# A change to a kernel

A Trainium2 kernel in raw Bass. Each change is traced through the code before it is run; then its result is given, and at the end why.

## The inputs

From the reference program:

~~~python
D_MODEL = 1024
BATCH = 1
SEQ = 1024
DEPTH = 2
NORM_EPS = 1e-6
D_FF = 4 * D_MODEL
QBLK = 128
NEG_INF = -1e30
FORCE_SCORE = 1e4
NUM_BUCKETS = 32
MAX_DISTANCE = 1024
LRU_WIDTH = D_MODEL // 2
LRU_BLOCKS = 8
LRU_BLOCK_DIM = LRU_WIDTH // LRU_BLOCKS
CONV_WIDTH = 4
LRU_C = 8.0
MLA_HEADS = 8
MLA_NOPE = 64
MLA_ROPE = 32
MLA_QK = MLA_NOPE + MLA_ROPE
MLA_V = 64
MLA_Q_RANK = 384
MLA_KV_RANK = 256
ROPE_THETA = 10000.0
HY_SPLITS = (LRU_WIDTH, LRU_WIDTH, MLA_Q_RANK, MLA_KV_RANK, MLA_ROPE)
HY_IN = sum(HY_SPLITS)
HY_OUT = LRU_WIDTH + MLA_HEADS * MLA_V
NSA_HEADS = 16
NSA_GROUPS = 2
NSA_HPG = NSA_HEADS // NSA_GROUPS
NSA_DK = 64
NSA_DV = 64
NSA_KV = NSA_GROUPS * NSA_DK
CMP_BLOCK = 32
CMP_STRIDE = 16
CMP_HIDDEN = 256
SLC_BLOCK = 64
SLC_TOPN = 8
WINDOW = 512
NSA_SPLITS = (NSA_HEADS * NSA_DK,) + (NSA_KV,) * 6 + (3 * NSA_HEADS,)
NSA_IN = sum(NSA_SPLITS)
NSA_OUT = NSA_HEADS * NSA_DV
N_EVEN = (DEPTH + 1) // 2
N_ODD = DEPTH // 2
~~~

The reference program's inputs, by name, type and shape:

~~~text
x: float32 [1, 1024, 1024]
rel_bias: float32 [32, 16]
norm_mix: float32 [2, 1024]
norm_mlp: float32 [2, 1024]
mlp_w1: float32 [2, 1024, 4096]
mlp_w2: float32 [2, 4096, 1024]
hy_w_in: float32 [1, 1024, 1696]
lru_conv_w: float32 [1, 4, 512]
lru_conv_b: float32 [1, 512]
lru_wa: float32 [1, 8, 64, 64]
lru_ba: float32 [1, 8, 64]
lru_wx: float32 [1, 8, 64, 64]
lru_bx: float32 [1, 8, 64]
lru_lambda: float32 [1, 512]
mla_q_norm: float32 [1, 384]
mla_kv_norm: float32 [1, 256]
mla_w_uq: float32 [1, 384, 768]
mla_w_ukv: float32 [1, 256, 1024]
mla_qn_q: float32 [1, 96]
mla_qn_k: float32 [1, 96]
hy_w_out: float32 [1, 1024, 1024]
nsa_w_in: float32 [1, 1024, 1840]
nsa_cmp_pos_k: float32 [1, 32, 64]
nsa_cmp_w1_k: float32 [1, 2048, 256]
nsa_cmp_w2_k: float32 [1, 256, 64]
nsa_cmp_pos_v: float32 [1, 32, 64]
nsa_cmp_w1_v: float32 [1, 2048, 256]
nsa_cmp_w2_v: float32 [1, 256, 64]
nsa_q_norm: float32 [1, 64]
nsa_k_norm: float32 [1, 3, 64]
nsa_w_out: float32 [1, 1024, 1024]
~~~

## The kernel

This version passes the check below. Parts that the changes do not touch are left out, as marked.

~~~python
from contextlib import ExitStack
import concourse.bass as bass
from concourse import mybir
F32 = mybir.dt.float32
F32R = mybir.dt.float32r
ALU = mybir.AluOpType
ACT = mybir.ActivationFunctionType
AX = mybir.AxisListType.X
P = 128
S = 1024
D = 1024
NT = S // P
# ... lines 13 to 50 left out
N_UP = 14
N_DOWN = 14
N_W = N_UP + N_DOWN
SUB_ORDER = (11, 12, 0, 1, 2, 3, 4, 5, 6, 7, 8, 9, 10, 13)
B11, B12, B21, B22 = range(4)
# ... lines 56 to 64 left out
def build_program(nc, xT, pieces, cst, sel, prm, gatew, relx, onehot, w1c, w2c, blkind, out):
    ctx = ExitStack()
    with ctx:
# ... lines 68 to 73 left out
        def at(name, word, shape, dt=F32):
            return nc.alloc_sbuf_tensor_at(name, shape, dt, offset=base + 4 * word)
# ... lines 76 to 128 left out
        RING = [A0 + 8192 + 1024 * i for i in range(4)] + [G0 + 1024 * i for i in range(3)]
        RH = [at("RH%d" % i, o, [P, HALF], F32R) for i, o in enumerate(RING)]
        RL = [at("RL%d" % i, o + HALF, [P, HALF], F32R) for i, o in enumerate(RING)]
# ... lines 132 to 224 left out
        hid_d = dram("hid_d", [N_UP, P, 7, HALF])
# ... lines 226 to 263 left out
            def __init__(self, sem, base):
                self.sem, self.base = sem, base
            def at(self, n):
                return self.sem, self.base + n
        s_raw = Again(l_cv, 12)
        s_shi = Again(l_conv, 4)
        s_slo = Again(l_gate, 8)
        u_add = Again(l_sig, 8)
        u_hi = Again(l_tanh, 4)
        u_lod = Again(l_exp, 4)
        u_lop = Again(l_ix, 4)
        f_up = Again(l_aa, 4)
        f_copy = Again(l_t2, 4)
        f_hid = Again(l_mult, 4)
        f_relu = Again(l_b, 8)
        sq21 = Again(l_scan, 4)
        f_dn = Again(l_done, 4)
        f_ev = Again(m_g, 5)
        f_res = Again(m_hi, 5)
        q_hi = Again(m_lo, 5)
        q_lo = Again(m_rs, 1)
        s_spill = Again(x_in[1], 16)
        f_back = Again(x_in[2], 16)
        p_out = Again(x_in[3], 16)
        p_in = Again(x_in[4], 16)
        u_in = [Again(oh_in, 32), Again(gw_in, 16)]
        f_out = [Again(cst_in, 16), Again(ones_ok, 1)]
        q_in = [Again(b_ready, 7), Again(b_evac, 7)]
        out_done = sem("out_done")
        w_in, t4_in, ki_in = sem("cmp_w_in"), sem("cmp_T4_in"), sem("block_rows_in")
        c_tp, c_mm, c_gelu, c_out, c_sm, c_sd, c_gate = (
            sem("cmp_" + x) for x in "TP mm gelu out small sd gate".split())
        gd_in = sem("gains_in")
        k_sc, k_tr, k_hi, k_lo, k_cp, k_zero = (sem("nsa_k_" + x) for x in "scaled tr hi lo copied zero".split())
        q_zero = sem("q_rows_zero")
        cb_in = sem("cb_in")
        t_st, t_tr, t_hi, t_lo = (sem("q_" + x) for x in "staged T hi lo".split())
        t_sv = [sem("q_saved0"), sem("q_saved1")]
        e_qk, e_add, e_max, e_sub, e_exp, e_norm, e_acc, e_gated, e_tp, e_tpev, e_pv, e_o = (
            sem("c_" + x) for x in "qk add max sub exp norm acc gated tp tpev pv o".split())
        i_tp, i_tpev, i_mm, i_dve, i_mtr, i_mtrev, i_sv = (
            sem("imp_" + x) for x in "tp tpev mm dve mtr mtrev saved".split())
        a_in = [sem("head_q_in0"), sem("head_q_in1")]
        r_in = [sem("head_bias_in0"), sem("head_bias_in1")]
        x_qk, x_max, x_exp, x_ri, x_nm, x_t, x_cpa, x_cpv, x_pv, x_ev = (
            sem("attn_" + x) for x in "qk max exp rinv gated T copy_act copy_dve pv out".split())
        block = ctx.enter_context(nc.Block())
        MLP_UNITS = 2
        T0, T1 = slice(0, HALF), slice(HALF, S)
        U_SIDE = (((U_hi[:, 0:4, T0]), (U_lo[:, 0:4, T0])), (SH[0], SL[0]), (SH[1], SL[1]),
                  (U_hi[:, 4:8, T0], U_lo[:, 4:8, T0]), (SH[2], SL[2]), (U_hi[:, 0:4, T1], U_lo[:, 0:4, T1]),
                  (U_hi[:, 4:8, T1], U_lo[:, 4:8, T1]))
        def sub_tile(b, i):
            if b == 2:
                c, t = ((0, T1), (1, T1), (2, T1), (3, T1), (6, T0), (7, T0), (4, T1))[i]
                return U_hi[:, c, t], U_lo[:, c, t]
            if i in (0, 1, 6):
                c = (2 * i if i < 2 else 4) + b
                return U_hi[:, c, T0], U_lo[:, c, T0]
            k, c = (i - 2) // 2, (i - 2) % 2 * 2 + b
            return SH[k][:, c, :], SL[k][:, c, :]
        def sub_raw(q, i):
            if q < 2:
                return HO[1 - q][:, i, :]
            if q % 2 == 0:
                return RHA[:, i, :] if i < 4 else RHB[:, i - 4, :]
            if i == 0:
                return RHC[:]
            return (U_rawh, U_raw)[(i - 1) // 3][:, 5 + (i - 1) % 3, T1]
        def sub_no(L, q, i):
            return 98 * L + (2 * i + q + 1 if q < 2 else 7 * q + i + 1)
        def sub_free(L, q, i):
            if q < 2:
                return f_up.at(7 * (14 * L + 13) + (1, 1, 2, 2, 3, 3, 4)[i])
            if q == 2:
                return f_up.at(7 * (14 * L + 14))
            return f_dn.at(14 * (14 * L + 2 * ((q - 3) // 2) + 1) + 2 * i + 2)
        def ring_free(L, n, i):
            if n == 0:
                return p_out.at(128 * L + 64 * (i // 4 + 1))
# ... lines 344 to 352 stand in the diff
            if n < N_UP:
                return RAW8[n % 2][:, q // 2 * 4:q // 2 * 4 + 4, q % 2 * P:(q % 2 + 1) * P]
            return RAW[n % 2][:, q, :].rearrange("p (k c) -> p k c", k=2)
        def ring(t, n):
            return t[:].rearrange("p (k c) -> p k c", k=4 if n < N_UP else 2)
        def units_in(L, n):
            return 16 * (14 * L + n // 2 + 1) + 16 * sum(m >= N_UP and m % 2 == n % 2 for m in range(n + 1)) + 16 * 7 * L
        def dram_piece(p):
            return p if p < P_IN1 else p - 4 + MLP_PIECES
        U_BANKS = ((4, 5, 6), (0, 1, 2))
        PROD_BANK = (0, 2, 0, 1, 0, 2, 0)
        D_BANKS = ((2, 3), (0, 1))
        def down_bank(d, i):
            return (D_BANKS[d % 2], (4, 5), (6, 7))[PROD_BANK[i]]
        EV = ((1, 2), (3, 4), (5, 6), (7, 7), (8, 9), (10, 10), (11, 11))
        def index(k, half):
            return 2 * k - 1 + half
        def out_bank(n):
            return n % 8 if n % 8 < 4 else 4 + n % 2
        def bank_user(n):
            return max(m for m in range(-1, n) if m < 0 or out_bank(m) == out_bank(n))
        Z1_BANKS = (0, 1, 2, 4, 5, 6, 7)
        def word(i):
            return i % 4
        def alone(eng):
            eng.sem_inc(waited, 1)
        cos = cs[:, C_ROPE:C_ROPE + 128].rearrange("p (t d) -> p t d", t=NT)
        sin = cs[:, C_ROPE + 128:C_ROPE + 256].rearrange("p (t d) -> p t d", t=NT)
        M_ORDER = (7, 6, 5, 4, 3, 2, 1, 0)
        M_STEP = MH // 2 * NT
        M_ALL = 2 * M_STEP
        M_PREP = ((4, 5), (6,), (7, 0), (1,), (2,), (3,), (), ())
        M_FIRST = (4, 5, 6, 7, 0, 1, 2, 3)
        K_ORDER = (2, 3, 4, 5, 0, 1, 6, 7)
        M_EDGE = [[f(k for k in range(NT) if M_ORDER[k] // 4 == b) for f in (min, max)] for b in range(2)]
        def m_unit(U):
            return U // (2 * NT) * 2 + U % 2, M_ORDER[U // 2 % NT]
        def m_halves(U):
            n = m_unit(U)[1] + 1
            return [(j, 4 * j, min(n, 4 * j + 4)) for j in range(1 + (n > 4))]
        def m_prep_of(s):
            return [(s // NT + 1, j) for j in M_PREP[s % NT] if s // NT + 1 < MH // 2]
        M_SEQ = [("head", 0, j) for j in M_FIRST]
        for s_ in range(M_STEP):
            M_SEQ += [("prob", 2 * s_, j) for j, _, _ in m_halves(2 * s_)]
            M_SEQ += [("head", *x) for x in m_prep_of(s_)]
            M_SEQ += [("prob", 2 * s_ + 1, j) for j, _, _ in m_halves(2 * s_ + 1)]
        M_NO = {x: n for n, x in enumerate(M_SEQ)}
        M_BY = [x[1] % 2 if x[0] == "prob" else x[2] % 2 if x[1] or x[2] < 4 else 0 for x in M_SEQ]
        def m_copied(n):
            return (a_cpa, a_cpv)[M_BY[n]], sum(b == M_BY[n] for b in M_BY[:n + 1])
        def m_last(U):
            return M_NO["prob", U, m_halves(U)[-1][0]]
        SEL, WIN = 0, 1
        STEPS = [x for k in range(NT) for x in ((SEL, NT - 1 - k), (WIN, NT - 1 - k))]
        N_S = len(STEPS)
        N_U = 2 * N_S
        N_STEP = NH // 2 * N_S
        N_ALL = 2 * N_STEP
        def unit(U):
            br, i = STEPS[U // 2 % N_S]
            k0 = 0 if br == SEL else max(i - WB, 0)
            return U // N_U * 2 + U % 2, br, i, k0, i + 1 - k0
        def first_col(nb):
            return P if nb == 5 else 0
        def cmax(hd):
            return sums[:, 8 * (hd % 2):8 * (hd % 2) + 8]
        def high(hd):
            return (QHH2, QHH)[hd // 2 % 2][:, hd % 2]
        def low_mask(hd):
            return (QLM2, QLM)[hd // 2 % 2][:, hd % 2]
        def out_T(b):
            t = ps[:, b, P - 1:P]
            return bass.AP(t.tensor, t.offset, [list(t.ap[0]), [P, 4], [-1, P]])
        def turned_q(rows):
            t = ps[0:rows, 0, P - 1:P]
            return bass.AP(t.tensor, t.offset, [list(t.ap[0]), [P, NT], [-1, P]])
        def mixed(c):
            return ZQ[:, :, c * P:(c + 1) * P]
        def max_on_pool(hd):
            return hd % 2 == 1
        def chunks(U, par=None):
            return sum(1 + (unit(V)[4] > 4) for V in range(U) if par is None or V % 2 == par)
# ... lines 436 to 445 left out
        def mlp_pe(pe, first_units, mm3, piece_read, pieces_read_now, sum_squares, spread, p0, layer):
# ... lines 447 to 481 left out
            def fast_up(u):
                gu = N_UP * layer + u
                for i in range(7):
# ... lines 485 to 502 left out
                    for k in range(4):
                        w = slice(k * P, (k + 1) * P)
                        last = mm3(ps[:, b, :], RH[i][:, w], RL[i][:, w], U_SIDE[i][0][:, k, :], U_SIDE[i][1][:, k, :],
                                   k == 0 and i in (0, 1, 3), k == 3, i not in (0, 1, 3))
                    last.then_inc(f_up.sem, 1)
            def fast_down(d):
                gd, n = N_DOWN * layer + d, N_UP + d
                for i in range(7):
# ... lines 511 to 523 left out
                    for m in range(2):
                        if i in (2, 4, 5, 6):
                            pe.wait_ge(*f_ev.at(11 * gd + EV[(0, 2, 1, 4)[(2, 4, 5, 6).index(i)]][m]))
                        for k in range(2):
                            w = slice(k * 256 + m * P, k * 256 + (m + 1) * P)
                            a_hi, a_lo = sub_tile((d // 2 * 2 + k) % 3, i)
                            last = mm3(ps[:, down_bank(d, i)[m], :], RH[i][:, w], RL[i][:, w], a_hi, a_lo,
# ... lines 531 to 542 left out
            for u in range(N_UP):
                fast_up(u)
            for d in range(N_DOWN):
                fast_down(d)
            pe.wait_ge(*f_ev.at(11 * N_DOWN * (layer + 1)))
            down(0, 0)
            down(1, 1)
        def mlp_act(act, layer):
# ... lines 551 to 566 left out
            def unit_high(n, i):
                w = N_W * L + n
# ... lines 569 to 573 left out
                src = ring(RT[i], n) if i in (1, 2) else quarter(n, (B11, None, None, B21, B12, B22, B11)[i])
                A(ring(RH[i], n), src, ACT.Copy).then_inc(u_hi.sem, 1)
            def put_aside(u, j):
                gu = N_UP * L + u
# ... lines 578 to 581 left out
            def hidden_last(u):
                gu = N_UP * L + u
# ... lines 584 to 612 left out
            for u in range(N_UP):
                for i in range(7):
# ... lines 615 to 619 left out
                    if u == N_UP - 1:
# ... lines 621 to 623 left out
            for d in range(N_DOWN - 1):
                for i in range(7):
                    unit_high(N_UP + d + 1, i)
                    if d + 2 < N_DOWN:
# ... lines 628 to 635 left out
        def mlp_dve(dve, sum_first, norm_steps, layer):
# ... lines 637 to 639 left out
            def comb_sum(j):
                A11, A12, A21, A22 = H[:, 0:4, T0], H[:, 4:8, T0], H[:, 0:4, T1], H[:, 4:8, T1]
                o, x, y, op = ((A22, A21, A22, ALU.add), (A21, A11, A21, ALU.subtract), (A11, A22, A11, ALU.subtract),
                               (A12, A12, A11, ALU.subtract))[j]
# ... lines 644 to 647 left out
            def comb_low(j):
# ... lines 649 to 651 left out
                V_.tensor_tensor(lo, src, hi.bitcast(F32), ALU.subtract).then_inc(s_slo.sem, 1)
            def unit_low(n, i):
                w = N_W * L + n
                dve.wait_ge(*u_hi.at(7 * w + i + 1))
                if i == 2:
                    dve.wait_ge(*u_add.at(4 * w + 4))
                src = ring(RT[i], n) if i in (1, 2) else quarter(n, (B11, None, None, B21, B12)[i])
                V_.tensor_tensor(ring(RL[i], n), src, ring(RH[i], n).bitcast(F32),
                                 ALU.subtract).then_inc(u_lod.sem, 1)
            def hidden_out(u, j):
                gu = N_UP * L + u
# ... lines 663 to 670 left out
                dve.wait_ge(*f_hid.at(10 * gu + 2 * j + 1))
                V_.scalar_tensor_tensor(o, o, 0.0, o, ALU.max, ALU.mult).then_inc(f_hid.sem, 1)
            def hidden_sums(u):
                gu = N_UP * L + u
                t = [HO[u % 2][:, i, :] for i in range(7)]
                dve.wait_ge(*sq21.at(gu + 1))
                dve.wait_ge(*f_hid.at(10 * gu + 6))
                V_.tensor_tensor(t[1], H21[:], t[6], ALU.add).then_inc(f_hid.sem, 1)
                V_.tensor_tensor(t[4], t[0], H21[:], ALU.subtract).then_inc(f_hid.sem, 1)
                dve.wait_ge(*f_hid.at(10 * gu + 7))
                V_.tensor_tensor(t[2], t[1], t[0], ALU.subtract).then_inc(f_hid.sem, 1)
                dve.wait_ge(*f_hid.at(10 * gu + 9))
                V_.tensor_tensor(t[5], t[3], t[2], ALU.subtract).then_inc(f_hid.sem, 1)
            def sub_low(q, i):
                dve.wait_ge(*q_hi.at(sub_no(L, q, i)))
                hi, lo = sub_tile(q % 3, i)
                V_.tensor_tensor(lo, sub_raw(q, i), hi.bitcast(F32), ALU.subtract).then_inc(q_lo.sem, 1)
            def collect(d, i):
                gd = N_DOWN * L + d
                c0, c1 = (4 if i in (1, 2, 4, 5) else 0) + 2 * (d % 2), T1 if i in (1, 4, 6) else T0
                b = down_bank(d, i)
                first = d == 0 and i in (0, 1, 2, 6)
                if i in (0, 1, 2, 4):
                    for m in range(2):
                        o = H[:, c0 + m, c1]
                        dve.wait_ge(*f_dn.at(14 * gd + 2 * i + m + 1))
                        if i == 4:
                            dve.wait_ge(*f_ev.at(11 * gd + EV[1][m]))
                        elif d >= 2:
                            dve.wait_ge(*f_ev.at(11 * (gd - 2) + EV[(3, 4, 5)[i]][m]))
                        if first:
                            V_.tensor_copy(o, ps[:, b[m], :]).then_inc(f_ev.sem, 1)
                        else:
                            V_.tensor_tensor(o, o, ps[:, b[m], :], ALU.add).then_inc(f_ev.sem, 1)
                    return
                o = H[:, c0:c0 + 2, c1]
                dve.wait_ge(*f_dn.at(14 * gd + 2 * i + 2))
                if i < 6:
                    dve.wait_ge(*f_ev.at(11 * gd + (2 if i == 3 else 6)))
                elif d >= 2:
                    dve.wait_ge(*f_ev.at(11 * (gd - 2) + 11))
                if first:
                    V_.tensor_copy(o, ps[:, b[0]:b[0] + 2, :]).then_inc(f_ev.sem, 1)
                else:
                    V_.tensor_tensor(o, o, ps[:, b[0]:b[0] + 2, :], ALU.add).then_inc(f_ev.sem, 1)
            def add_residual(j):
                c = (0, 1, 4, 5)[j]
                dve.wait_ge(*f_back.at(96 * L + (64 if j < 2 else 96)))
                dve.wait_ge(*f_ev.at(11 * (14 * L + 2 * j + 1)))
                V_.tensor_tensor(H[:, c, :], H[:, c, :], RES[j % 2][:], ALU.add).then_inc(f_res.sem, 1)
            def hidden(s, m):
                dve.wait_ge(hh, 8 * L + 4 * s + m + 1)
                V_.tensor_tensor(hid_lo[s][:, m, :], PHR[s][:, m, :], hid_hi[s][:, m, :].bitcast(F32), ALU.subtract
                                 ).then_inc(hl, 1)
            comb_sum(0)
            comb_sum(1)
            comb_sum(2)
            comb_low(0)
            comb_sum(3)
            comb_low(1)
            for i in range(5):
                unit_low(0, i)
            comb_low(2)
            comb_low(3)
            for u in range(N_UP):
                unit_low(u + 1, 0)
                if u:
                    hidden_sums(u - 1)
                if u == N_UP - 1:
                    for i in range(2):
                        sub_low(0, i)
                        sub_low(1, i)
                unit_low(u + 1, 1)
                if u == N_UP - 1:
                    for i in range(2, 4):
                        sub_low(0, i)
                        sub_low(1, i)
                unit_low(u + 1, 2)
                if u == N_UP - 1:
                    for i in range(4, 7):
# ... lines 751 to 759 stand in the diff
                    if d == 0 and i == 1:
                        hidden_sums(N_UP - 1)
                        dve.wait_ge(*stored(L, 13))
                    if d == 1 and i == 0:
                        dve.wait_ge(*f_back.at(96 * L + 64))
# ... lines 765 to 771 stand in the diff
                    if i == 3 and d in (1, 3, 5, 7):
                        add_residual(d // 2)
                    if d == N_DOWN - 1 and i in (4, 5):
                        hidden(0, 2 * (i - 4))
                        hidden(0, 2 * (i - 4) + 1)
                if d + 2 < N_DOWN:
                    sub_low(d + 2, 6)
            for m in range(4):
                hidden(1, m)
            def add_one(n, s, dc):
                cols = slice(s * HALF, (s + 1) * HALF)
                dve.wait_ge(dn_ready, (n + n0) * 8 + dc + 2)
                dve.wait_ge(dn_free, (n + n0) * 8 + dc + 4)
                V_.tensor_tensor(H[:, dc, cols], H[:, dc, cols], ps[:, 4 + dc % 4, :], ALU.add
                                 ).then_inc(dn_free, 1)
            def add(n, s, sum_first=None):
                for dc in range(KC):
                    add_one(n, s, dc)
                    if sum_first and dc:
                        sum_first(2, dc - 1)
            dve.wait_ge(*f_ev.at(11 * N_DOWN * (L + 1)))
            add(MLP_UNITS - 2, 0, None if layer else sum_first)
            if layer:
                add(MLP_UNITS - 1, 1)
            else:
                norm_steps(2, G_MIX1, lambda dc: add_one(MLP_UNITS - 1, 1, dc))
        def mlp_pool(pool, split_one, layer):
            G_ = nc.gpsimd
            L = layer
            def unit_sums(n):
                w = N_W * L + n
                R = [quarter(n, k) for k in range(4)]
                pool.wait_ge(*u_in[n % 2].at(units_in(L, n)))
                pool.wait_ge(*ring_free(L, n, 1))
                G_.tensor_tensor(ring(RT[1], n), R[B12], R[B11], ALU.subtract).then_inc(u_add.sem, 1)
                pool.wait_ge(*u_add.at(4 * w + 1))
                G_.tensor_tensor(R[B12], R[B22], R[B12], ALU.subtract).then_inc(u_add.sem, 1)
                pool.wait_ge(*u_add.at(4 * w + 2))
# ... lines 810 to 826 stand in the diff
                pool.wait_ge(split_hi, p0 + 2 + j + 4)
                G_.tensor_tensor(U_lo[:, 4 * j:4 * j + 4, T1], U_raw[:, 4 * j:4 * j + 4, T1],
                                 U_hi[:, 4 * j:4 * j + 4, T1].bitcast(F32), ALU.subtract).then_inc(ready, 1)
        def mlp_sp(sp, load, layer):
            L = layer
            p0 = (P_MLP0, P_MLP1)[L]
            dma = nc.sync.dma_start
            def spill(half, c):
                cols = (T0, T1)[half]
                sp.wait_ge(o_added, 16 * L + 8 * half + c + 1)
                dma(hm_d[:, c, cols], H[:, c, cols]).then_inc(s_spill.sem, 16)
            def load_plain(j):
                sp.wait_ge(used, p0 + j - 3)
# ... lines 840 to 847 stand in the diff
                d = n - N_UP
                for k in range(2):
                    src = pieces[M_PIECE[L] + 5 + 2 * SUB_ORDER[d // 2 * 2 + k]].rearrange("p (q j c) -> p q j c", q=4, j=2)
                    dma(RAW[n % 2][:, :, k * 256:(k + 1) * 256], src[:, :, d % 2, :]).then_inc(u_in[n % 2].sem, 16)
            def store_plain(s, m):
                sp.wait_ge(sq_ok, (s + MLP_UNITS * L) * 4 + m + 1)
                dma(hp_d[s, :, m, :], PH[s][m][:]).then_inc(p_out.sem, 16)
            def store_hidden(u):
                sp.wait_ge(*f_hid.at(10 * (14 * L + u) + 10))
                dma(hid_d[u], HO[u % 2][:]).then_inc(f_out[u % 2].sem, 16)
            def load_sub(q):
                src = hid_d[SUB_ORDER[q]]
                sp.wait_ge(*stored(L, SUB_ORDER[q]))
                if q >= 4:
                    sp.wait_ge(*q_lo.at(sub_no(L, q - 2, 6)))
                else:
                    sp.wait_ge(*f_up.at(7 * (14 * L + 14)))
                if q % 2 == 0:
                    dma(RHA[:], src[:, 0:4, :]).then_inc(q_in[0].sem, 16)
                    dma(RHB[:], src[:, 4:7, :]).then_inc(q_in[0].sem, 16)
                else:
                    dma(RHC[:], src[:, 0, :]).then_inc(q_in[1].sem, 16)
                    dma(U_rawh[:, 5:8, T1], src[:, 1:4, :]).then_inc(q_in[1].sem, 16)
                    dma(U_raw[:, 5:8, T1], src[:, 4:7, :]).then_inc(q_in[1].sem, 16)
            def load_residual(j):
                if j >= 2:
                    sp.wait_ge(*f_res.at(4 * L + j - 1))
                dma(RES[j % 2][:], hm_d[:, (0, 1, 4, 5)[j], :]).then_inc(f_back.sem, 16)
            for c in range(KC):
                spill(0, c)
            sp.wait_ge(*s_spill.at(128 * (2 * L + 1)))
            spill(1, 0)
            spill(1, 1)
            load_plain(0)
            spill(1, 2)
            spill(1, 3)
            load_plain(1)
            for c in range(4, KC):
                spill(1, c)
            sp.wait_ge(x_lo, KC + L * KC)
            load_unit(0)
            for m in range(4):
                store_plain(0, m)
            sp.wait_ge(*p_out.at(128 * L + 64))
            for m in range(4):
                store_plain(1, m)
            sp.wait_ge(used, p0 + 2)
            load_unit(1)
            for u in range(N_UP):
                load_unit(u + 2)
                if u and u - 1 < 11:
                    store_hidden(u - 1)
            load_sub(2)
            load_sub(3)
            store_hidden(13)
            load_unit(N_UP + 2)
            sp.wait_ge(*q_lo.at(sub_no(L, 1, 6)))
            sp.wait_ge(*stored(L, 13))
            for c in (2, 6):
                dma(H[:, c:c + 2, :], hm_d[:, c:c + 2, :]).then_inc(f_back.sem, 16)
            load_residual(0)
            load_residual(1)
            for d in range(N_DOWN):
                if d and N_UP + d + 2 < N_W:
                    load_unit(N_UP + d + 2)
                if d == 3:
                    load_residual(2)
                if d == 5:
                    load_residual(3)
                if d + 4 < N_DOWN:
                    load_sub(d + 4)
            sp.wait_ge(*q_lo.at(98 * (L + 1)))
            sp.wait_ge(*f_dn.at(14 * (14 * L + 12)))
            for j in range(2):
                dma(U_raw[:, 4 * j:4 * j + 4, T1], pieces[M_PIECE[L] + 1 + 2 * j].rearrange("p (c n) -> p c n", c=4)).then_inc(p_in.sem, 16)
            sp.wait_ge(*p_out.at(128 * (L + 1)))
            for s in range(2):
                dma(PHR[s][:], hp_d[s]).then_inc(p_in.sem, 16)
        SP_COUNT = 27
        Z0 = 28
        ZE = 28
        def z0_freed(n):
            c, half = n // 2, n % 2
            if c < 4:
                return z_scaled, n + 1
            if c < 10:
                return z_evac, 2 * (c - 4) + half + 1
            return z_evac, 12 + 4 * (c - 10) + half + 1
        Z1_UNITS = 30
        N_SQ1 = 3 * NT
        XL0 = KC
        HD0 = 3 * NT
        @block.sync
        def _(sp):
            def load(t, p):
                if isinstance(t, int) and 4 * t + p < 4:
                    pass
                else:
                    sp.wait_ge(used, t * 4 + (p - 3))
                nc.sync.dma_start(W_raw[:, p % 4, :], pieces[t * 4 + dram_piece(p), :, :]).then_inc(loaded[p % 4], 16)
            for p, piece in enumerate((0, 1, 4, 5, 6, 2, 3, 7, 8, 9, 10, 11)):
                if p >= 4:
                    sp.wait_ge(used, p - 3)
                if p == 1:
                    for k in (2, 3, 4):
                        c0, c1 = X_PARTS[k]
                        if k < 4:
                            sp.wait_ge(x_in[k - 2], 16)
                        nc.sync.dma_start(H[:, c0:c1, :], xT[:, c0:c1, :]).then_inc(x_in[k], 16)
                    nc.sync.dma_start(oh[:], onehot[:, :]).then_inc(oh_in, 16)
                    nc.sync.dma_start(rel[:], relx[:, :]).then_inc(oh_in, 16)
                    nc.sync.dma_start(cs[:], cst[:, :]).then_inc(cst_in, 16)
                    nc.sync.dma_start(gains[0:DK, :], prm[0:DK, G_Q1:G_Q1 + 4]).then_inc(gd_in, 16)
                    nc.sync.dma_start(gains[DK:P, :], prm[0:DK, G_Q1:G_Q1 + 4]).then_inc(gd_in, 16)
                    nc.sync.dma_start(gw[:], gatew[:, :, :, :]).then_inc(gw_in, 16)
                    for k in (2, 4):
                        sp.wait_ge(x_in[k], 16)
                nc.sync.dma_start(W_raw[:, p % 4, :], pieces[piece, :, :]).then_inc(loaded[p % 4], 16)
            sp.wait_ge(a_pv, M_STEP)
            sp.wait_ge(a_max, M_ALL)
            for p in (12, 13):
                load(0, p)
            mlp_sp(sp, load, 0)
            sp.wait_ge(hl, 2 + 8)
            sp.wait_ge(*u_lod.at(5 * N_W))
            sp.wait_ge(*u_lop.at(2 * N_W))
            sp.wait_ge(*f_res.at(4))
            with sp.Fori(0, 2) as t:
                for j in range(4):
                    load(t, P_IN1 + j)
            nc.sync.dma_start(cs[:, C_REV:C_ROPE + 256], sel[:, :]).then_inc(const_in, 16)
            nc.sync.dma_start(blk_d[:, :, :], blkind[:, :, :]).then_inc(ki_in, 16)
            def load_w1(kv):
                sp.wait_ge(used, P_KC1 + 1 + kv)
                for k in range(2 * kv, 2 * kv + 2):
                    nc.sync.dma_start(W1C[k][:], w1c[:, kv, 8 * (k % 2):8 * (k % 2) + 8, :]).then_inc(w_in, 16)
            load_w1(0)
            sp.wait_ge(z_evac, 2 * NT + 4 + ZE)
            sp.wait_ge(h_red, 2 * NT + HD0)
            for kv in range(2):
                for g in range(NG):
                    rows = slice(DK * g, DK * (g + 1))
                    j = 2 * (1 - kv) + g
                    nc.sync.dma_start(T4[0:DK, j, :], KCV[rows, kv, :]).then_inc(t4_in, 16)
                    nc.sync.dma_start(T4[DK:P, j, 0:S - 1], KCV[rows, kv, 1:S]).then_inc(t4_in, 16)
            sp.wait_ge(w_in, 32)
            load_w1(1)
            sp.wait_ge(w_in, 64)
            sp.wait_ge(c_tp, 2)
            nc.sync.dma_start(W2C[:], w2c[:, :, :, :]).then_inc(w_in, 16)
            sp.wait_ge(z_evac, Z1_UNITS + ZE)
            sp.wait_ge(b_out, 48)
            for b in range(P // 16):
                src = ec_d[0:1, 0:1, b:b + 1]
                nc.sync.dma_start(CB[16 * b:16 * b + 16].rearrange("p g h n -> p (g h) n")[:, :, 0:63],
                                  bass.AP(src.tensor, src.offset, [[70, 16], [1120, NH], [1, 63]])).then_inc(cb_in, 16)
            sp.wait_ge(k_lo, 4)
            sp.wait_ge(ki_in, 16)
            nc.sync.dma_start(KS2[DK:DK + NSEL, :, :].bitcast(F32), blk_d[:, :, :]).then_inc(ki_in, 16)
            sp.wait_ge(c_out, 1)
            def load_bias(hd):
                k = hd // 2 % 2
                if hd >= 4:
                    sp.wait_ge(x_max, (hd // 2 - 1) * N_U)
                src = es_d[hd:hd + 1, :]
                src = bass.AP(src.tensor, src.offset, [[1, P], [1, S]])
                nc.sync.dma_start((RSB, RSB2)[k][:, hd % 2, :], src).then_inc(r_in[k], 16)
                src = ew_d[hd:hd + 1, :]
                src = bass.AP(src.tensor, src.offset, [[1, P], [1, RW]])
                nc.sync.dma_start(RWB[:, hd % 4, :], src).then_inc(r_in[k], 16)
            def load_q(hd):
                k = hd // 2 % 2
                if hd >= 4:
                    sp.wait_ge(x_qk, (hd // 2 - 1) * N_U)
                nc.sync.dma_start(high(hd)[0:DK].bitcast(F32), qh_d[hd]).then_inc(a_in[k], 16)
                nc.sync.dma_start(high(hd)[DK:P].bitcast(F32), qh_d[hd]).then_inc(a_in[k], 16)
                nc.sync.dma_start(low_mask(hd)[0:DK].bitcast(F32), ql_d[hd]).then_inc(a_in[k], 16)
                nc.sync.dma_start(low_mask(hd)[DK:DK + NSEL].bitcast(F32), mk_d[hd // HPG]).then_inc(a_in[k], 16)
            def save_mask(g):
                sp.wait_ge(i_mtrev, g + 1)
                nc.sync.dma_start(mk_d[g], MT16[g][:]).then_inc(i_sv, 16)
            load_bias(0)
            load_bias(1)
            for hd in range(NH):
                sp.wait_ge(t_hi, hd + 1)
                nc.sync.dma_start(qh_d[hd], QHH[0:DK, hd % 2, :].bitcast(F32)).then_inc(t_sv[hd % 2], 16)
                sp.wait_ge(t_lo, hd + 1)
                nc.sync.dma_start(ql_d[hd], QLM[0:DK, hd % 2, :].bitcast(F32)).then_inc(t_sv[hd % 2], 16)
                if hd == 13:
                    save_mask(0)
                    sp.wait_ge(i_sv, 16)
                    for k in range(2):
                        sp.wait_ge(t_sv[k], 32 * 6)
                    sp.wait_ge(k_zero, 2)
                    load_q(0)
                    load_q(1)
            sp.wait_ge(e_qk, NH)
            for k in range(2):
                sp.wait_ge(t_sv[k], 32 * (NH // 2))
            load_q(2)
            load_q(3)
            sp.wait_ge(e_add, NH)
            load_bias(2)
            load_bias(3)
            save_mask(1)
            sp.wait_ge(i_sv, 32)
            for p in range(P_OUT1, P_OUT1 + 2):
                load(0, p)
            for hd in range(4, NH):
# ... lines 1057 to 1064 left out
        def _(pool):
# ... lines 1066 to 1072 left out
            def split_low(t, p):
                k = p % 4
                pool.wait_ge(split_hi, t * 4 + (p + 4))
                nc.gpsimd.tensor_tensor(W_lo[:, k, :], W_raw[:, k, :], W_hi[:, k, :].bitcast(F32), ALU.subtract
# ... lines 1077 to 1099 left out
            for k in range(4):
# ... lines 1101 to 1103 left out
                m = nc.gpsimd.tensor_tensor(W_lo[:, 0, cols], W_raw[:, 0, cols], W_hi[:, 0, cols].bitcast(F32), ALU.subtract)
# ... lines 1105 to 1134 left out
            for U in range(M_ALL):
# ... lines 1136 to 1142 left out
                if U == 4 * NT + 1:
                    pool.wait_ge(split_hi, P_OUT0 + 4)
                    nc.gpsimd.tensor_tensor(W_lo[:, P_OUT0 % 4, :], W_raw[:, P_OUT0 % 4, :], W_hi0[:].bitcast(F32), ALU.subtract
# ... lines 1146 to 1195 left out
            def below_max(hd):
                pool.wait_ge(e_max, hd + 1)
                p = PC[hd % 5][:]
                nc.gpsimd.tensor_tensor(p, p, cmax(hd).unsqueeze(2).to_broadcast([P, NT, NCMP]), ALU.subtract).then_inc(e_sub, 1)
# ... lines 1200 to 2189 left out
        def _(dve):
# ... lines 2191 to 2216 left out
            def low(k, half, c):
                q, cols = index(k, half), slice(half * HALF, (half + 1) * HALF)
                dve.wait_ge(n_hi, KC * q + c + 1)
                V_.tensor_tensor(U_lo[:, c, cols], NU[1][:, c % 2, :] if k == 2 else H[:, c, cols], U_hi[:, c, cols].bitcast(F32),
                                 ALU.subtract).then_inc(n_lo, 1)
# ... lines 2222 to 2304 left out
            for c in range(KC):
                dve.wait_ge(n_hi, c + 1)
                V_.scalar_tensor_tensor(U_lo[:, c, :], H[:, c, :], pr[:, G_MIX0 + c:G_MIX0 + c + 1],
                                        U_hi[:, c, :].bitcast(F32), ALU.mult, ALU.subtract).then_inc(n_lo, 1)
# ... lines 2309 to 2393 left out
            for c in range(KVC):
                dve.wait_ge(m_hi, c + 1)
                V_.tensor_tensor(kvl_lo[:, c, :], kvlat[:, c, :], kvl_hi[:, c, :].bitcast(F32), ALU.subtract
# ... lines 2397 to 2420 left out
            V_.tensor_tensor(k1, k1, t2, ALU.subtract).then_inc(m_krope, 1)
# ... lines 2422 to 2426 left out
            for c in range(QRC):
                dve.wait_ge(m_hi, KVC + c + 1)
                V_.tensor_tensor(ql_lo[:, c, :], qlat[:, c, :], ql_hi[:, c, :].bitcast(F32), ALU.subtract
# ... lines 2430 to 2449 left out
            def q_finish(k, part):
# ... lines 2451 to 2478 left out
                else:
                    dve.wait_ge(q_nrm, 8 * k + 6)
                    V_.tensor_tensor(X1, X1, t2, ALU.subtract).then_inc(q_nrm, 1)
# ... lines 2482 to 2522 left out
            def mix_low(c):
                dve.wait_ge(x_hi, K_ORDER.index(c) + 1)
                V_.tensor_tensor(U_lo2[:, c - 6, :] if c >= 6 else U_lo[:, c, :], lr[:, c, :] if c < 4 else MIX[:, c - 4, :], U_hi[:, c, :].bitcast(F32),
                                 ALU.subtract).then_inc(x_lo, 1)
            def weight_low(j):
                k, cols = (P_OUT0 + 1) % 4, slice(j * HALF, (j + 1) * HALF)
                dve.wait_ge(split_hi, P_OUT0 + 5)
                m = V_.tensor_tensor(W_lo[:, k, cols], W_raw[:, k, cols], W_hi[:, k, cols].bitcast(F32), ALU.subtract)
# ... lines 2531 to 2622 left out
            def key_low(n):
# ... lines 2624 to 2627 left out
                V_.scalar_tensor_tensor(stack[DK:P, g, cols], ps[DK:P, 4 + n % 4, :], gains[DK:P, 2 + j:3 + j],
                                        hi[DK:P, g, cols].bitcast(F32), ALU.mult, ALU.subtract).then_inc(k_lo, 1)
            def q_low(hd):
# ... lines 2631 to 2634 left out
                V_.scalar_tensor_tensor(QLM[0:DK, hd % 2, :].rearrange("p (t n) -> p t n", t=NT), turned_q(DK), q_gain8[0:DK],
                                        QHH[0:DK, hd % 2, :].rearrange("p (t n) -> p t n", t=NT).bitcast(F32),
                                        ALU.mult, ALU.subtract).then_inc(t_lo, 1)
# ... lines 2638 to 2665 left out
            V_.scalar_tensor_tensor(CKS[DK:P, :, 0:NCMP], ps[DK:P, 6, 0:P].rearrange("p (g n) -> p g n", g=NG)[:, :, 0:NCMP],
                                    gains[DK:P, 1:2], CK2[DK:P, :, 0:NCMP].bitcast(F32), ALU.mult, ALU.subtract
                                    ).then_inc(k_lo, 1)
            def cmp_bias(hd):
# ... lines 2670 to 2681 left out
                V_.scalar_tensor_tensor(p, bank(2, 2).rearrange("p (t n) -> p t n", t=NT)[:, :, g * DK:g * DK + NCMP], -1.0, cb,
                                        ALU.mult, ALU.subtract).then_inc(e_add, 1)
# ... lines 2684 to 2771 left out
            for c in range(KC):
                dve.wait_ge(x_hi, c + 1 + XL0)
                V_.tensor_tensor(U_lo[:, c, :].rearrange("p (t n) -> p t n", t=NT), mixed(c),
                                 U_hi[:, c, :].rearrange("p (t n) -> p t n", t=NT).bitcast(F32), ALU.subtract).then_inc(x_lo, 1)
# ... lines 2776 to 2894 left out
~~~

## The check

Each version is built for the chip and then run in the instruction-level simulator with its race detector on. The run must end, and the outputs must be finite and agree with the reference within bounds. A version can fail by a data race, a semaphore race, a deadlock, NaN or inf, wrong values, a read of memory that it has not written, or a refusal by the build. The simulator fills memory that was never written with NaN and refuses most reads of bytes that still belong to an earlier tile.

## Change 1, to the kernel above

~~~diff
--- before.py
+++ after.py
@@ -344,9 +344,14 @@
             if n <= N_UP:
                 return f_up.at(7 * (14 * L + n - 1) + i + 1)
             return f_dn.at(14 * (14 * L + n - 15) + 2 * i + 2)
+        def n_low(n):
+            return 5 if n < N_UP else 3
+        def low_sum(L, n):
+            return sum(n_low(m) for m in range(N_W)) * L + sum(n_low(m) for m in range(n))
         def unit_ready(L, n, i):
             w = N_W * L + n
-            return u_lod.at(5 * w + i + 1) if i < 5 else u_lop.at(2 * w + i - 4)
+            x = n_low(n)
+            return u_lod.at(low_sum(L, n) + i + 1) if i < x else u_lop.at(7 * w - low_sum(L, n) + i + 1 - x)
         def stored(L, u):
             return f_out[u % 2].at(16 * (6 * L + (5 if u == 13 else u // 2) + 1))
         def quarter(n, q):
@@ -751,9 +756,11 @@
                         sub_low(0, i)
                         sub_low(1, i)
                 hidden_out(u, 0)
-                unit_low(u + 1, 3)
+                if u + 1 < N_UP:
+                    unit_low(u + 1, 3)
                 hidden_out(u, 1)
-                unit_low(u + 1, 4)
+                if u + 1 < N_UP:
+                    unit_low(u + 1, 4)
                 hidden_out(u, 2)
             for d in range(N_DOWN):
                 for i in range(7):
@@ -765,7 +772,7 @@
                     if d in (2, 4, 6, 8) and i == 0:
                         dve.wait_ge(*f_res.at(4 * L + d // 2))
                     collect(d, i)
-                    if 1 <= i <= 5 and d + 1 < N_DOWN:
+                    if 1 <= i <= 3 and d + 1 < N_DOWN:
                         unit_low(N_UP + d + 1, i - 1)
                     if i and d + 2 < N_DOWN:
                         sub_low(d + 2, i - 1)
@@ -810,17 +817,17 @@
                 pool.wait_ge(*ring_free(L, n, 2))
                 G_.tensor_tensor(ring(RT[2], n), R[B12], R[B11], ALU.add).then_inc(u_add.sem, 1)
                 pool.wait_ge(*u_add.at(4 * w + 3))
-                pool.wait_ge(*u_lod.at(5 * w + 1))
+                pool.wait_ge(*u_lod.at(low_sum(L, n) + 1))
                 G_.tensor_tensor(R[B11], R[B21], ring(RT[2], n), ALU.subtract).then_inc(u_add.sem, 1)
                 pool.wait_ge(*u_add.at(4 * w + 4))
             def unit_low(n, i):
                 w = N_W * L + n
                 pool.wait_ge(*u_hi.at(7 * w + i + 1))
-                G_.tensor_tensor(ring(RL[i], n), quarter(n, (B22, B11)[i - 5]), ring(RH[i], n).bitcast(F32), ALU.subtract
+                G_.tensor_tensor(ring(RL[i], n), quarter(n, (B21, B12, B22, B11)[i - 3]), ring(RH[i], n).bitcast(F32), ALU.subtract
                                  ).then_inc(u_lop.sem, 1)
             for n in range(N_W):
                 unit_sums(n)
-                for i in range(5, 7):
+                for i in range(n_low(n), 7):
                     unit_low(n, i)
             p0 = (P_MLP0, P_MLP1)[L]
             for j in range(2):
@@ -840,8 +847,8 @@
                 dma(W_raw[:, (p0 + j) % 4, :], pieces[M_PIECE[L] + 2 * j]).then_inc(loaded[(p0 + j) % 4], 16)
             def load_unit(n):
                 if n >= 2:
-                    sp.wait_ge(*u_lod.at(5 * (N_W * L + n - 1)))
-                    sp.wait_ge(*u_lop.at(2 * (N_W * L + n - 1)))
+                    sp.wait_ge(*u_lod.at(low_sum(L, n - 1)))
+                    sp.wait_ge(*u_lop.at(7 * (N_W * L + n - 1) - low_sum(L, n - 1)))
                 if n < N_UP:
                     dma(RAW8[n % 2][:], pieces[M_PIECE[L] + 4 + 2 * n].rearrange("p (k c) -> p k c", k=KC)).then_inc(u_in[n % 2].sem, 16)
                     return
~~~

### Trace

1. The diff, hunk by hunk.
- Hunk 1 adds `n_low` (5 for up units, 3 for down units) and `low_sum`. It rewrites `unit_ready`, the values PE takes from `u_lod` (alias of `l_exp`, base 4) and `u_lop` (alias of `l_ix`, base 4).
- Hunk 2, DVE, up loop: `unit_low(u + 1, 3)` and `(u + 1, 4)` are skipped when `u + 1` is 14.
- Hunk 3, DVE, down loop: the range `1 <= i <= 5` shrinks to `1 <= i <= 3`, so only pieces 0 to 2 of each down unit stay on DVE.
- Hunk 4, Pool: the `u_lod` wait in `unit_sums` is recounted. `unit_low` takes four quarters with index `i - 3`, and its loop starts at `n_low(n)`. Buffers: `RL[3]`, `RL[4]`, `RH[3]`, `RH[4]`, quarters B21 and B12.
- Hunk 5, SP: the two waits of `load_unit` are recounted.

2. Do the new counts match the increments? Per layer, DVE makes 14·5 + 14·3 = 112 increments of `u_lod` and Pool makes 14·2 + 14·4 = 84 of `u_lop`, 196 = 7·28 together.
- For L=0, n=0, i=5: `u_lop.at(0 - 0 + 5 + 1 - 5)` = at(1), which is Pool's first.
- For n=13, i=4: `u_lod.at(65 + 5)` = at(70), DVE's last for the up units.
- For n=14, i=3: 7·14 − 70 + 3 + 1 − 3 = 29. Pool has made 28 increments for units 0 to 13, so 29 is piece 3 of unit 14.
- For n=27, i=6: 189 − 109 + 4 = 84, the last.
- For L=1, n=0, i=0: `low_sum(1, 0)` = 112, giving at(113). The formulas are consistent with each other.

3. Does the DVE code produce exactly these? Before the loop, `for i in range(5): unit_low(0, i)` gives 5. Trip u=0 does five pieces of unit 1. Trip u=12 does five of unit 13. Trip u=13 does pieces 0, 1, 2 of unit 14 and skips 3 and 4. Total: 5 + 13·5 + 3 = 73 = 70 + 3. In the down loop, d=0 does pieces 0, 1, 2 of unit 15 at i = 1, 2, 3. d=12 does those of unit 27. d=13 is stopped by `d + 1 < N_DOWN`. Total 73 + 13·3 = 112, as step 2 has it.

4. Are the operands of the moved pieces right? The old DVE tuple `(B11, None, None, B21, B12)` gives B21 for 3 and B12 for 4. The new Pool tuple `(B21, B12, B22, B11)[i - 3]` gives B21, B12, B22, B11 for 3 to 6, the same quarters. For up units Pool starts at 5 and takes B22, B11 as before. ACT's tuple agrees at all four places. Every operand is in SBUF, as for Pool's old pieces; the rule that GpSimd has no PSUM access is not touched.

5. Is B12 in its final state when Pool reads it? `G_.tensor_tensor(R[B12], R[B22], R[B12], ...)` is the second sum, and `unit_sums` ends with `pool.wait_ge(*u_add.at(4 * w + 4))`, before `unit_low`. B21 is only read. B11 is rewritten by the fourth sum, after `u_lod.at(low_sum(L, n) + 1)`, which is DVE's piece 0. For n=14 that is 71 = 70 + 1, and piece 0 is still on DVE. Closed.

6. Can Pool overwrite `RL[3]` while PE reads it? `pool.wait_ge(*u_hi.at(7 * w + i + 1))` orders Pool behind ACT's write of `RH[3]`. ACT's own ring wait stands in left-out lines 569 to 573; DVE relied on the identical `u_hi` wait and value, so the order supplied is the one for the same slot. The matmul reads of `RH[i]` and `RL[i]` belong to the same `mm3` calls. The printed lines show no new hole here.

7. Does the longer Pool list close a cycle in layer 0? Pool at unit 15 waits for `u_hi` of pieces 3 to 6 in order, which ACT issues in order 0 to 6. Before the change Pool already waited for piece 6 of each unit before `unit_sums(n + 1)`. Pieces 3 and 4 need only earlier ACT pieces, so no new circular need appears. PE at piece 3 of unit 15 waits for `u_lop` 28 + 4 + 1 = 33, produced before Pool takes piece 6. Closed.

8. May `load_unit` refill a buffer too soon? n=16 goes into `RAW[0]`, last held by unit 14. It waits for `low_sum(0, 15)` = 73 on `u_lod` and 105 − 73 = 32 on `u_lop`: exactly all pieces of units 0 to 14. n=15 goes into buffer 1 and waits for 70 and 28, all of units 0 to 13. Closed.

9. Are there other users of the old totals? In the sync block, right after `mlp_sp(sp, load, 0)`, two lines remain outside every hunk:
`sp.wait_ge(*u_lod.at(5 * N_W))`
`sp.wait_ge(*u_lop.at(2 * N_W))`
N_W is 28. The first asks for `l_exp` ≥ 4 + 140 = 144. After layer 0 DVE has brought it to 4 + 112 = 116. The second asks for `l_ix` ≥ 4 + 56 = 60 while Pool reaches 88; it passes, but it comes after the first.

10. Could anything supply the missing 28 increments? The printed writer of `u_lod` is DVE's `unit_low`. Another unseen increment of `l_exp` in between would also shift layer 1's values, since `low_sum(1, 0)` counts from 112 with base 4. So the next 28 must come from layer 1: five per up unit, thus units 0 to 5 of L=1. Those pieces wait for `u_hi.at(7 * 28 + ...)`. Their raw weights come from `load_unit` in the second layer's `mlp_sp` on SP, whose first load, `RAW8[0]`, follows this wait in SP's program. Pool's `unit_sums(0)` of L=1 likewise waits for `u_in[0].at(units_in(1, 0))`, which SP's DMA must raise.

11. What stops first? SP also owes, after the wait, the weights `load(t, P_IN1 + j)`, the constants `sel` and `blkind`, and everything up to the second MLP. With SP held at 116 < 144, PE, ACT, DVE and Pool run out of second-layer weights and stop. The cycle is SP → DVE's layer-1 `u_lod` → layer-1 inputs → SP. It occurs on every schedule, as both counts are fixed.

12. Ranking. Steps 2 to 8 show layer 0's new hand-over counts, operands and buffer reuse to be consistent, so no race or wrong value precedes the end of the first MLP in the printed lines. Step 9's stale `5 * N_W` is certain and is met as soon as SP leaves `mlp_sp` for layer 0. The expected failure is a hang with SP waiting for 144 on `l_exp`, which stays at 116.

Verdict before the run: it deadlocks (chance of passing: 2 in 100).

### Result

The version deadlocked.

~~~text
DeadlockException: Deadlock detected!
simulate(): machine quiescent with 16 timeline(s) still parked — deadlock:
  core 0 I-1849: parked on SemWait { wait: SyncWait { sync_type: semaphore, id: 102, ant_name: Some("piece_loaded2"), wait_mode: sem_ge_reg, wait_value: None, wait_reg: Some("Pool_tmp_1846") }, receive_overhead_ns: 8 }
  core 0 I-20395: parked on SemWait { wait: SyncWait { sync_type: semaphore, id: 128, ant_name: Some("norm_ms"), wait_mode: sem_ge_imm, wait_value: Some(5), wait_reg: None }, receive_overhead_ns: 8 }
  core 0 I-25439: parked on SemWait { wait: SyncWait { sync_type: semaphore, id: 127, ant_name: Some("norm_ssq"), wait_mode: sem_ge_imm, wait_value: Some(5), wait_reg: None }, receive_overhead_ns: 7 }
[cut]
~~~

## Trying a fix

Step 9 found it: 112 increments cannot meet `u_lod.at(5 * N_W)`. Pool's parked `piece_loaded2` wait is likely downstream; SP's own line lies beyond the cut. The repair recounts both waits as 112 and 84, since `2 * N_W` = 56 covers only units 0 to 20.

~~~diff
--- before.py
+++ after.py
@@ -977,6 +977,6 @@
             mlp_sp(sp, load, 0)
             sp.wait_ge(hl, 2 + 8)
-            sp.wait_ge(*u_lod.at(5 * N_W))
-            sp.wait_ge(*u_lop.at(2 * N_W))
+            sp.wait_ge(*u_lod.at(low_sum(1, 0)))
+            sp.wait_ge(*u_lop.at(7 * N_W - low_sum(1, 0)))
             sp.wait_ge(*f_res.at(4))
             with sp.Fori(0, 2) as t:
~~~

`low_sum(1, 0)` is 70 + 42 = 112 and `7 * N_W - low_sum(1, 0)` is 84, so SP waits for 116 on `l_exp` and 88 on `l_ix`, the exact totals of the first layer. Both are reached without anything from the second layer. The remaining risk is an old count of `u_lod` or `u_lop` in a left-out line, or a hazard in the second MLP that the hang hid. The printed counts make a pass likely. Chance of passing: 88 in 100.

The patched version passed the check.

The pass confirms that the two recounted waits end the hang and that the moved pieces hold in the simulator; the patched version was not run on a chip. The patch cures the fault and gives up no part of the change. Only the first line was needed to end the hang, since the old second wait asked for less than Pool reaches. No run tested the `u_lop` line alone: the preceding `hl` wait likely already implies its count, as DVE's last `hidden` calls follow `collect(13, 6)`, which waits for PE's last use of Pool's pieces. PE's own wait for those pieces stands in left-out lines. The printed lines show no other stale total.

## Why change 1 failed

The rule comes from the code: a wait's value must be reached by increments that do not themselves depend on what the waiter does after that wait. In the kernel before the change, these lines were protected because their constants matched the split: DVE made five increments for each of the 28 units and Pool two. A chip would hang too, since the arithmetic depends on no checker rule; not run there.

The trace in hindsight. Step 9 decided the case by searching for users of the old totals outside the hunks, and steps 10 and 11 hold where they close the cycle. The passing run bears out steps 5 to 8 for the simulator: the moved pieces, the ring slots and the `load_unit` counts stand unchanged in the patched version. Step 6 rested on left-out ACT lines, and step 10 in part on the second `mlp_sp` call and on any other writer of `l_exp`, neither of them printed.

To carry over. When a change moves work between engines and alters how often each increments its semaphore, recount every wait on both semaphores, including those after the loop or in another engine's block that still use the old per-unit constant. A total that is now too high hangs where the missing increments never come or depend on what the waiter does after the wait. One that is too low can let the wait pass early, which is safe only where something else gives the order.
